# A change to a kernel

A Trainium2 kernel in Tile for eight cores. Each change is traced through the code before it is run; then its result is given, and at the end why.

## The inputs

From the reference program:

~~~python
D_MODEL = 1024
BATCH = 1
SEQ = 512
DEPTH = 2
CHUNK = 64
D_FF = 2816
SSD_WIDTH = D_MODEL // 2
SSD_HEAD_DIM = 64
SSD_HEADS = SSD_WIDTH // SSD_HEAD_DIM
SSD_GROUPS = 2
SSD_STATE = 64
SSD_CONV = 4
SSD_CONV_DIM = SSD_WIDTH + 2 * SSD_GROUPS * SSD_STATE
HG_WIDTH = D_MODEL - SSD_WIDTH
HG_HEADS = 8
HG_VAL_HEAD = HG_WIDTH // HG_HEADS
HG_KEY_HEAD = 64
HG_KEY_DIM = HG_HEADS * HG_KEY_HEAD
HG_CHUNK = 16
D_MIX = SSD_WIDTH + HG_WIDTH
D_PROJ = SSD_WIDTH + SSD_CONV_DIM + SSD_HEADS + 2 * HG_KEY_DIM + 2 * HG_WIDTH
NORM_EPS = 1e-6
kernel_name = "hymba_ssd_hgrn2_macaron_trunk"
_drawn_inputs = setup_float32
def setup_float32(seed: int = 0) -> dict:
    key = jax.random.key(0)
    ks = jax.random.split(key, 24)
    f32 = jnp.float32
    def nrm(k, shape, fan_in):
        return jax.random.normal(k, shape, f32) * (fan_in ** -0.5)
    def gain(k, shape):
        return 1.0 + 0.05 * jax.random.normal(k, shape, f32)
    u = jax.random.uniform(ks[11], (DEPTH, SSD_HEADS), f32)
    dt0 = jnp.exp(u * (jnp.log(0.1) - jnp.log(0.001)) + jnp.log(0.001))
    dt_bias = dt0 + jnp.log(-jnp.expm1(-dt0))
    return {
        "x": jax.random.normal(ks[0], (BATCH, SEQ, D_MODEL), f32),
        "ffn1_norm": gain(ks[1], (DEPTH, D_MODEL)),
        "ffn1_w_gate": nrm(ks[2], (DEPTH, D_MODEL, D_FF), D_MODEL),
        "ffn1_w_up": nrm(ks[3], (DEPTH, D_MODEL, D_FF), D_MODEL),
        "ffn1_w_down": nrm(ks[4], (DEPTH, D_FF, D_MODEL), D_FF),
        "mix_norm": gain(ks[5], (DEPTH, D_MODEL)),
        "w_in": nrm(ks[6], (DEPTH, D_MODEL, D_PROJ), D_MODEL),
        "ssd_conv_w": nrm(ks[7], (DEPTH, SSD_CONV, SSD_CONV_DIM), SSD_CONV),
        "ssd_conv_b": 0.02 * jax.random.normal(ks[8], (DEPTH, SSD_CONV_DIM), f32),
        "ssd_dt_bias": dt_bias,
        "ssd_a_log": jnp.log(jax.random.uniform(ks[9], (DEPTH, SSD_HEADS), f32, 1.0, 16.0)),
        "ssd_d": gain(ks[10], (DEPTH, SSD_HEADS)),
        "ssd_norm_w": gain(ks[12], (DEPTH, SSD_WIDTH)),
        "hg_lb_logits": 0.5 * jax.random.normal(ks[13], (DEPTH, HG_KEY_DIM), f32),
        "hg_norm_w": gain(ks[14], (DEPTH, HG_VAL_HEAD)),
        "w_out": nrm(ks[15], (DEPTH, D_MIX, D_MODEL), D_MIX),
        "ffn2_norm": gain(ks[16], (DEPTH, D_MODEL)),
        "ffn2_w_gate": nrm(ks[17], (DEPTH, D_MODEL, D_FF), D_MODEL),
        "ffn2_w_up": nrm(ks[18], (DEPTH, D_MODEL, D_FF), D_MODEL),
        "ffn2_w_down": nrm(ks[19], (DEPTH, D_FF, D_MODEL), D_FF),
        "final_norm": gain(ks[20], (D_MODEL,)),
    }
def setup_float32(seed=0):
    import zlib
    import numpy as np
    out = dict(_drawn_inputs(seed))
    spreads = {}
    factors = {'ssd_conv_b': 2.851}
    for name, (base, spread) in spreads.items():
        noise = np.random.default_rng([zlib.crc32(name.encode()), seed]).standard_normal(out[name].shape)
        drawn = base * np.exp(spread * noise) if base else spread * noise
        out[name] = __import__('jax').numpy.asarray(drawn.astype(out[name].dtype))
    for name, factor in factors.items():
        out[name] = (out[name] * factor).astype(out[name].dtype)
    return out
def setup_inputs():
    return {k: jnp.asarray(v).astype(jnp.bfloat16) for k, v in setup_float32(0).items()}
~~~

## The kernel

This version passes the check below.

~~~python
import numpy as np
import ml_dtypes
import concourse.bass as bass
from concourse import mybir
BF = mybir.dt.bfloat16
F32 = mybir.dt.float32
ACTF = mybir.ActivationFunctionType
ALU = mybir.AluOpType
EPS = 1e-6
SHARD = ("core_a", "core_b", "hbm")
NH = 2
HT = 512 // NH
TS = HT // 8
NB = HT // 128
FT = [(0, 128), (128, 128), (256, 96)]
C_HALF, C_TRI, C_STR, C_NEG, C_M16, C_NORM, C_CHK, C_ROWB = (0, 128, 256, 384, 512, 640, 704, 712)
C_N = 840
R_TA, R_TB, R_LB, R_YN, R_N = 0, 8, 16, 18, 34
def input_shard_spec():
    return {
        "ffn1_w_gate": (None, None, SHARD),
        "ffn1_w_up": (None, None, SHARD),
        "ffn1_w_down": (None, SHARD, None),
        "ffn2_w_gate": (None, None, SHARD),
        "ffn2_w_up": (None, None, SHARD),
        "ffn2_w_down": (None, SHARD, None),
    }
def _consts():
    c = np.zeros((128, C_N), np.float32)
    i = np.arange(128)
    c[:, C_HALF:C_HALF + 128] = 0.5 * np.eye(128)
    c[:, C_TRI:C_TRI + 128] = i[:, None] <= i[None, :]
    c[:, C_STR:C_STR + 128] = i[:, None] > i[None, :]
    c[:, C_NEG:C_NEG + 128] = -29952.0 * (i[:, None] > i[None, :])
    c[:, C_M16:C_M16 + 128] = (i[:, None] <= i[None, :]) & (i[:, None] // 16 == i[None, :] // 16)
    c[:64, C_NORM:C_NORM + 64] = 1.0 / 64
    c[64:, C_NORM:C_NORM + 64] = 1.0 / 256
    c[:, C_CHK:C_CHK + 8] = i[:, None] // 16 == np.arange(8)[None, :]
    c[[R_TB + 3, R_TB + 7], C_ROWB + 64:C_ROWB + 128] = 1.0
    return c.astype(ml_dtypes.bfloat16)
BIAS = {"F": 0.0, "M": 150.0, "T": 400.0, "U": 400.0}
class Op:
    def __init__(self, eng, fn, reads, writes, dur, lag=130):
        keys = lambda aps: {(ap.tensor.name, q) for ap in aps for q in range(ap.start_partition() // 64, (ap.start_partition() + ap.shape[0] + 63) // 64)}
        self.eng, self.fn, self.dur, self.lag = eng, fn, dur, 200 if eng == "P" else lag
        self.reads, self.writes = keys(reads), keys(writes)
class Lazy:
    def __init__(self, eng, name):
        self._eng, self._name = eng, name
    def __getattr__(self, meth):
        real, name = getattr(self._eng, meth), self._name
        def make(*a, **k):
            aps = [x for x in list(a) + list(k.values()) if isinstance(x, bass.AP)]
            n = 1
            for d in aps[0].shape[1:]:
                n *= d
            wide = n
            for x in aps[1:]:
                if "scan" in meth:
                    wide = 2 * n
            if name == "P":
                dur = max(16, 0.51 * n) * (4 if aps[-1].dtype == F32 else 1)
            elif name == "A":
                dur = 60 + 0.85 * n
            elif name == "G":
                dur = 60 + (0.87 if meth in ("memset", "tensor_copy") else 2.2) * n
            else:
                dur = 67 + (0.52 if meth == "tensor_scalar" else 1.04) * wide
            return Op(name, lambda: real(*a, **k), aps[1:] + ([aps[0]] if meth == "copy_predicated" else []), aps[:1], dur)
        return make
def kernel(tc, ins, outs):
    nc = tc.nc
    out = outs[0]
    V, A, P, SP, G = nc.vector, nc.scalar, nc.tensor, nc.sync, nc.gpsimd
    act = A.activation
    mm = P.matmul
    pid = nc.partition_id()
    grp = pid // 4
    groups = [list(range(8))]
    with tc.sbuf_pool(name="w", bufs=1) as wp, tc.sbuf_pool(name="k", bufs=2) as kp, \
            tc.psum_pool(name="ps", bufs=1) as pp:
        cst = wp.tile([128, C_N], BF, name="cst")
        rows = wp.tile([56, 128], BF, name="rows")
        rowb = wp.tile([R_N, 128], BF, name="rowb")
        xrow = wp.tile([64, 1024], BF, name="xrow")
        scb = wp.tile([128, 3, 2], BF, name="scb")
        identt = wp.tile([128, 128], BF, name="identt")
        ones1kt = wp.tile([128, 128], BF, name="ones1kt")
        onest = wp.tile([128, 64], BF, name="onest")
        onesf = wp.tile([128, 128], F32, name="onesf")
        epsc = wp.tile([128, 1], F32, name="epsc")
        ident, ones1k = identt[:], ones1kt[:]
        A.preload_act_table_set("natural_log_exp_and_others")
        cdram = nc.inline_tensor(_consts(), name="cst_tab")
        for h in range(NH):
            SP.dma_start(out=xrow[h * TS:(h + 1) * TS, :], in_=ins["x"][0, bass.ds(pid * TS + h * HT, TS), :])
        for n, nm in enumerate(("ffn1_norm", "mix_norm", "ffn2_norm")):
            A.dma_start(out=rows[n * 16:n * 16 + 16, :], in_=ins[nm][:, :].rearrange("l (k p) -> (l k) p", p=128))
        A.dma_start(out=rows[48:56, :], in_=ins["final_norm"][:].rearrange("(k p) -> k p", p=128))
        G.memset(identt[:], 0.0)
        G.affine_select(out=identt[:], in_=identt[:], compare_op=ALU.not_equal, fill=1.0, base=0,
                        pattern=[[-1, 128]], channel_multiplier=1)
        V.memset(ones1kt[:], 1.0 / 1024)
        V.memset(epsc[:], EPS)
        V.memset(onesf[:], 1.0)
        V.memset(onest[:], 1.0)
        brow = wp.tile([1, 2, 2, 128], BF, name="brow")
        oner = wp.tile([1, HT], BF, name="oner")
        V.memset(brow[:], 0.0)
        V.memset(oner[:], 1.0)
        Wgu, Wd, Wm, Wo = {}, {}, {}, {}
        todo = []
        pace = wp.tile([1, 4], BF, name="pace")
        def load(dst, src):
            todo.append((dst, src))
        def flush(n, gate=None):
            for _ in range(min(n, len(todo))):
                dst, src = todo.pop(0)
                if gate is not None:
                    SP.dma_start(out=pace[:], in_=gate)
                SP.dma_start(out=dst, in_=src)
        def load_ffn(l, n):
            g = wp.tile([128, 8, 704], BF, name=f"wgu{l}{n}")
            d = wp.tile([128, 3, 1024], BF, name=f"wd{l}{n}")
            wg = [ins[f"ffn{n}_w_{nm}"][l].rearrange("(k p) f -> p k f", p=128) for nm in ("gate", "up")]
            for j in range(2):
                for k in range(0, 8, 4):
                    load(g[:, k:k + 4, j * 352:j * 352 + 352], wg[j][:, k:k + 4, :])
            wd = ins[f"ffn{n}_w_down"]
            for k in range(2):
                load(d[:, k, :], wd[l, k * 128:k * 128 + 128, :])
            load(d[0:96, 2, :], wd[l, 256:352, :])
            Wgu[l, n], Wd[l, n] = g, d
        def load_mix(l):
            m = wp.tile([128, 8, 513], BF, name=f"wm{l}")
            w = ins["w_in"][l].rearrange("(k p) f -> p k f", p=128)
            cols = [(0, grp * 64 + 1024), (64, pid * 64 + 512), (128, grp * 64 + 1152), (192, pid * 64),
                    (256, pid * 64 + 2312), (320, pid * 64 + 1800), (384, pid * 64 + 2824), (448, pid * 64 + 1288)]
            for dst, src in cols:
                load(m[:, :, dst:dst + 64], w[:, :, bass.ds(src, 64)])
            load(m[:, :, 512:513], w[:, :, bass.ds(pid + 1280, 1)])
            Wm[l] = m
        def load_out(l):
            o = wp.tile([128, 8, 1024], BF, name=f"wo{l}", tag="wo")
            wo = ins["w_out"]
            for i, p0 in enumerate((64, 0)):
                w = wo[l, i * 512:i * 512 + 512, :].rearrange("(c p) n -> p c n", p=64)
                for c in range(0, 8, 4):
                    load(o[p0:p0 + 64, c:c + 4, :], w[:, c:c + 4, :])
            Wo[l] = o
        load_ffn(0, 1)
        flush(4)
        SP.dma_start(out=cst[:], in_=cdram[:, :])
        SP.dma_start(out=rowb[:], in_=cdram[0:R_N, C_ROWB:C_ROWB + 128])
        cw, cb = ins["ssd_conv_w"], ins["ssd_conv_b"]
        cwr = lambda s: cw[:, :, s].rearrange("l k c -> (l k) c")
        sB, sX, sC = bass.ds(grp * 64 + 512, 64), bass.ds(pid * 64, 64), bass.ds(grp * 64 + 640, 64)
        SP.dma_start(out=rowb[R_TA:R_TA + 8, 0:64], in_=cwr(sB))
        SP.dma_start(out=rowb[R_TA:R_TA + 8, 64:128], in_=cwr(sX))
        SP.dma_start(out=rowb[R_TB:R_TB + 8, 0:64], in_=cwr(sC))
        SP.dma_start(out=rowb[R_LB:R_LB + 2, 64:128], in_=ins["hg_lb_logits"][:, bass.ds(pid * 64, 64)])
        SP.dma_start(out=rowb[R_YN:R_YN + 16, 64:128], in_=ins["ssd_norm_w"][:, :].rearrange("l (c p) -> (l c) p", p=64))
        for l in range(2):
            SP.dma_start(out=rowb[R_YN + 8 * l:R_YN + 8 * l + 8, 0:64], in_=ins["hg_norm_w"][l:l + 1, :].to_broadcast([8, 64]))
        SP.dma_start(out=brow[0:1, :, 0, 0:64], in_=cb[:, sB].unsqueeze(0))
        SP.dma_start(out=brow[0:1, :, 0, 64:128], in_=cb[:, sX].unsqueeze(0))
        SP.dma_start(out=brow[0:1, :, 1, 0:64], in_=cb[:, sC].unsqueeze(0))
        for n, nm in enumerate(("ssd_a_log", "ssd_dt_bias", "ssd_d")):
            for l in range(2):
                SP.dma_start(out=scb[:, n, l:l + 1], in_=ins[nm][l:l + 1, bass.ds(pid, 1)].to_broadcast([128, 1]))
        load_mix(0)
        load_out(0)
        load_ffn(0, 2)
        load_ffn(1, 1)
        load_mix(1)
        half = cst[:, C_HALF:C_HALF + 128]
        tri = cst[:, C_TRI:C_TRI + 128]
        strict = cst[:, C_STR:C_STR + 128]
        negm = cst[:, C_NEG:C_NEG + 128]
        m16 = cst[:, C_M16:C_M16 + 128].bitcast(mybir.dt.uint16)
        chk = cst[:, C_CHK:C_CHK + 8]
        PB = {"F": 2, "M": 2, "B": 1}
        def psA(name, dt=F32, tag="M"):
            return pp.tile([128, 2, 256], dt, name=name, tag=tag, bufs=PB[tag])
        def psS(shape, name, dt=F32):
            return pp.tile(shape, dt, name=name, tag="S", bufs=2)
        def psR(shape, name, dt=F32):
            return pp.tile(shape, dt, name=name, tag="R", bufs=1)
        hrecv = [wp.tile([128, 8, 8, TS], BF, name=f"hrecv{h}") for h in range(NH)]
        precv = [wp.tile([128, 8, 8, TS], BF, name=f"precv{h}") for h in range(NH)]
        yrecv = [wp.tile([128, 8, TS], BF, name=f"yrecv{h}") for h in range(NH)]
        frecv = [wp.tile([128, 8, 256], BF, name=f"frecv{h}") for h in range(NH)]
        xT = [wp.tile([128, 8, TS], F32, name=f"xT{h}") for h in range(NH)]
        raw = [wp.tile([128, 2, 3 + 512], BF, name=f"raw{l}") for l in range(2)]
        SM = [wp.tile([128, NB, 128], BF, name=f"sm{i}") for i in range(NH)]
        for t in raw:
            G.memset(t[:, :, 0:3], 0.0)
        for t in SM:
            G.memset(t[:], 0.0)
        import contextlib
        stk = contextlib.ExitStack()
        stk.enter_context(tc.manual_schedule())
        shared = [t[:] for t in hrecv + precv + yrecv + frecv]
        with tc.collective(replica_groups=groups, shared_outs=shared, sems=2 + 4 * 3 * NH) as cc:
            nsem = [0]
            def exch_now(dst, src, **kw):
                s = cc.sems[nsem[0]]
                nsem[0] += 1
                inc = cc.remote_dma_broadcast_einops(dst, src, remote_sem=s, **kw)
                cc.wait_inc(s, inc, acquire=[dst])
            xps = psA("xps", BF)
            xp = xps[:].rearrange("p a b -> p (a b)").rearrange("p (k t) -> p k t", k=8)
            for k in range(8):
                P.transpose(xp[:, k, :], xrow[:, k * 128:(k + 1) * 128], ident[0:64, 0:64])
            for h in range(NH):
                V.tensor_copy(xT[h][:], xp[:, :, h * TS:(h + 1) * TS])
            tabp = psS([128, 56], "tabp", BF)
            tab = wp.tile([128, 56], F32, name="tab")
            P.transpose(tabp[:], rows[:], ident[0:56, 0:56])
            V.tensor_copy(tab[:], tabp[:])
            V, A, P, G = (Lazy(e, n) for e, n in ((nc.vector, "V"), (nc.scalar, "A"), (nc.tensor, "P"), (nc.gpsimd, "G")))
            act, mm = A.activation, P.matmul
            def exch(dst, src, **kw):
                return Op("G", lambda: exch_now(dst, src, **kw), [src], [dst], 100, 1300 if "rearrange" in kw and dst.shape[1] * dst.shape[2] <= 256 else 3400)
            def run(gen):
                for op in gen:
                    op.fn()
            def rsqrt_ms(dst, src, n0, n1):
                yield act(dst, src, ACTF.Ln, bias=epsc[n0:n1, 0:1])
                yield act(dst, dst, ACTF.Exp, scale=-0.5)
            def norm(h, widx, last=False):
                sq = kp.tile([128, 8, TS], BF, name="sq")
                yield act(sq[:], xT[h][:], ACTF.Square)
                xw = kp.tile([128, 8, TS], F32, name="xw")
                yield G.tensor_tensor(xw[:], xT[h][:], tab[:, widx * 8:widx * 8 + 8].unsqueeze(2).to_broadcast([128, 8, TS]), ALU.mult)
                st = psR([128, TS], "st")
                for k in range(8):
                    yield mm(st[:], lhsT=ones1k, rhs=sq[:, k, :], start=(k == 0), stop=(k == 7))
                rs = kp.tile([128, TS], F32, name="rs")
                yield from rsqrt_ms(rs[:], st[:], 0, 128)
                hs = kp.tile([128, 8, TS], BF, name="hs")
                yield V.tensor_tensor(hs[:], xw[:], rs[:].unsqueeze(1).to_broadcast([128, 8, TS]), ALU.mult)
                if not last:
                    yield exch(hrecv[h][:], hs[:], repeat="R p k t -> S p R k t")
                    return
                fo = kp.tile([128, 256], BF, name="fo")
                fp = psR([128, 1, 256], "fp", BF)
                for q in range(4):
                    for j in range(2):
                        yield P.transpose(fp[32 * q:32 * q + 32, 0, j * 128:j * 128 + 128], hs[:, 2 * q + j, :], ident,
                                    tile_position=(0, 32 * q))
                yield V.tensor_copy(fo[:], fp[:, 0, :])
                yield exch(frecv[h][:], fo[:], repeat="R p f -> S p R f")
                for q in range(4):
                    SP.dma_start(out=out[0, h * HT:(h + 1) * HT, q * 256:q * 256 + 256].rearrange("(r p) f -> p r f", p=TS),
                                 in_=frecv[h][32 * q:32 * q + 32])
            run(norm(0, 0))
            flush(3)
            run(norm(1, 0))
            flush(2)
            tb = wp.tile([128, R_N], F32, name="tb")
            diag = wp.tile([128, 2, 2, 4, 128], BF, name="diag")
            scf = wp.tile([128, 3, 2], F32, name="scf")
            acol = wp.tile([128, 2], F32, name="acol")
            diagD = wp.tile([128, 2, 64], BF, name="diagD")
            lbw = wp.tile([128, 8], F32, name="lbw")
            w = lambda i, n=1: lbw[64:128, i:i + n]
            lbc, lnoml = w(4), w(6)
            def setup_pe():
                V, A, P = nc.vector, nc.scalar, nc.tensor
                tbp = psS([128, R_N], "tbp", BF)
                P.transpose(tbp[:], rowb[:], ident[0:R_N, 0:R_N])
                V.tensor_copy(tb[:], tbp[:])
                for l in range(2):
                    for j in range(2):
                        for k in range(4):
                            c = (R_TA, R_TB)[j] + 4 * l + k
                            V.tensor_scalar(diag[:, l, j, k, :], ident, tb[:, c:c + 1], None, ALU.mult)
            def setup_act():
                V, act = nc.vector, nc.scalar.activation
                V.tensor_copy(scf[:], scb[:])
                act(acol[:], scf[:, 0, :], ACTF.Exp)
                V.tensor_scalar(acol[:], acol[:], -1.0, None, ALU.mult)
                V.memset(diagD[:], 0.0)
                for l in range(2):
                    V.tensor_scalar(diagD[64:128, l, :], ident[64:128, 64:128], scf[64:128, 2, l:l + 1], None, ALU.mult)
                L0, L1 = tb[64:128, R_LB:R_LB + 1], tb[64:128, R_LB + 1:R_LB + 2]
                V.tensor_tensor(w(0), L0, L1, ALU.max)
                V.tensor_tensor(w(1), L0, w(0), ALU.subtract)
                V.tensor_tensor(w(2), L1, w(0), ALU.subtract)
                act(w(1, 2), w(1, 2), ACTF.Exp)
                V.tensor_tensor(w(3), w(1), w(2), ALU.add)
                V.reciprocal(w(3), w(3))
                V.tensor_tensor(w(4), w(2), w(3), ALU.mult)
                V.tensor_tensor(w(5), w(1), w(3), ALU.mult)
                act(w(6), w(5), ACTF.Ln)
            def ffn(l, n, h):
                g, d = Wgu[l, n], Wd[l, n]
                hr = hrecv[h]
                a = kp.tile([128, 3, HT], BF, name="a")
                npace = 2 if (l, n, h) == (0, 1, 0) else 1
                def glu(fi, ps):
                    M = FT[fi][1]
                    e = kp.tile([128, HT], F32, name="e")
                    yield act(e[0:M], ps[0:M, 0, :], ACTF.Exp, scale=-1.0)
                    up = kp.tile([128, HT], BF, name="up")
                    yield act(up[0:M], ps[0:M, 1, :], ACTF.Copy)
                    gs = kp.tile([128, HT], F32, name="gs")
                    yield V.tensor_scalar(e[0:M], e[0:M], 1e18, None, ALU.min)
                    yield V.tensor_tensor(gs[0:M], up[0:M], ps[0:M, 0, :], ALU.mult)
                    yield act(e[0:M], e[0:M], ACTF.Ln, bias=1.0)
                    yield act(e[0:M], e[0:M], ACTF.Exp, scale=-1.0)
                    yield V.tensor_tensor(a[0:M, fi, :], gs[0:M], e[0:M], ALU.mult)
                    flush(npace, a[0:1, fi, 0:4])
                prev = None
                for fi, (f0, M) in enumerate(FT):
                    ps = psA("gu", tag="F")
                    for j in range(2):
                        for k in range(8):
                            yield mm(ps[0:M, j, :], lhsT=g[:, k, j * 352 + f0:j * 352 + f0 + M], rhs=hr[:, :, k, :],
                               start=(k == 0), stop=(k == 7))
                        if j == 0 and fi > 0:
                            yield from glu(fi - 1, prev)
                        if j == 1 and fi == 2:
                            yield from glu(fi, ps)
                    prev = ps
                snd = kp.tile([128, 8, 8, TS], BF, name="snd")
                dn = {}
                def down(q, fis):
                    if q not in dn:
                        dn[q] = psA("dn", tag="F")
                    for j in range(2):
                        dc = 2 * q + j
                        for fi in fis:
                            M = FT[fi][1]
                            yield mm(dn[q][:, j, :], lhsT=d[0:M, fi, dc * 128:dc * 128 + 128], rhs=a[0:M, fi, :],
                               start=(fi == 0 and j == 0), stop=(fi == 2 and j == 1))
                def evac(q):
                    for j in range(2):
                        dst = snd[:, :, 2 * q + j, :]
                        src = dn[q][:, j, :].rearrange("p (s t) -> p s t", s=8)
                        if j == 0:
                            yield V.tensor_copy(dst, src)
                        else:
                            yield act(dst, src, ACTF.Copy)
                    flush(npace, snd[0:1, 0, 2 * q + 1, 0:4])
                yield from down(0, (0, 1))
                yield from down(1, (0, 1))
                yield from down(0, (2,))
                yield from evac(0)
                yield from down(1, (2,))
                yield from evac(1)
                yield from down(2, (0, 1, 2))
                yield from evac(2)
                yield from down(3, (0, 1, 2))
                yield from evac(3)
                yield exch(precv[h][:], snd[:], rearrange="R p S k t -> S p R k t")
            def ffn_tail(h, widx, last=False):
                ps = psR([128, 8, TS], "red")
                for r in range(8):
                    yield mm(ps[:], lhsT=half, rhs=precv[h][:, r, :, :], start=(r == 0), stop=(r == 7))
                yield V.tensor_tensor(xT[h][:], xT[h][:], ps[:], ALU.add)
                yield from norm(h, widx, last)
            SS32 = [wp.tile([64, 64], F32, name=f"ss32_{l}") for l in range(2)]
            HS32 = [wp.tile([128, 64], F32, name=f"hs32_{l}") for l in range(2)]
            def mix(l, h):
                m, hr = Wm[l], hrecv[h]
                W = lambda nm, dt=F32, fr=HT: kp.tile([128, fr], dt, name=nm, bufs=1)
                if (l, h) == (0, 0):
                    setup_act()
                def proj(ps, j, c0):
                    for k in range(8):
                        yield mm(ps[:, j, :], lhsT=m[:, k, c0 + j * 128:c0 + j * 128 + 128], rhs=hr[:, :, k, :],
                           start=(k == 0), stop=(k == 7))
                psb = psA("pb", tag="B")
                eb = kp.tile([128, 2, HT], F32, name="eb", bufs=1)
                ef, egq = eb[64:128, 0, :], eb[:, 1, :]
                f = psb[64:128, 0, :]
                KV = W("KV", BF)
                yield from proj(psb, 0, 256)
                yield act(ef, f, ACTF.Exp, scale=-1.0)
                yield V.tensor_scalar(ef, ef, 1e18, None, ALU.min)
                yield from proj(psb, 1, 256)
                l1T = W("l1T"); l1 = l1T[64:128]
                yield act(l1, ef, ACTF.Ln, bias=1.0)
                if l == 1:
                    l2T = W("l2T"); l2 = l2T[64:128]
                    yield act(l2, ef, ACTF.Ln, bias=1.0, scale=lbc)
                yield act(egq, psb[:, 1, :], ACTF.Exp, scale=-1.0)
                tT = W("tT"); t = tT[64:128]
                yield V.tensor_tensor(t, l1, f, ALU.add)
                psa = psA("pa")
                rw = raw[l]
                r0 = 3 + HT * h
                yield from proj(psa, 0, 0)
                yield V.tensor_scalar(egq, egq, 1e18, None, ALU.min)
                yield act(KV[0:64, :], psb[0:64, 0, :], ACTF.Copy)
                BT = W("BT"); B = BT[64:128]
                for b in range(NB):
                    s_ = slice(b * 128, b * 128 + 128)
                    if l == 0:
                        yield V.tensor_tensor_scan(B[:, s_], onesf[64:128, :], l1[:, s_], 0.0, ALU.mult, ALU.subtract)
                    else:
                        yield V.tensor_tensor_scan(B[:, s_], l2[:, s_], l1[:, s_], 0.0, ALU.add, ALU.subtract)
                yield act(egq, egq, ACTF.Ln, bias=1.0)
                yield act(rw[:, 0, r0:r0 + HT], psa[:, 0, :], ACTF.Copy)
                yield from proj(psa, 1, 0)
                yield act(rw[:, 1, r0:r0 + HT], psa[:, 1, :], ACTF.Copy)
                yield act(egq, egq, ACTF.Exp, scale=-1.0)
                Bc = B.rearrange("p (c i) -> p c i", i=16)
                B4 = B.rearrange("p (b c i) -> p b c i", c=8, i=16)
                bmT = W("bmT"); bm = bmT[64:128]
                yield V.tensor_tensor(bm.rearrange("p (c i) -> p c i", i=16), Bc,
                                Bc[:, :, 7:8].to_broadcast([64, HT // 16, 16]), ALU.subtract)
                RT = kp.tile([128, NB, 8], F32, name="RT"); R = RT[64:128]
                yield V.tensor_tensor(R[:, :, 0:7], B4[:, :, 1:8, 7], B4[:, :, 0:7, 7], ALU.subtract)
                yield V.tensor_tensor(R[:, :, 7], B4[:, :, 7, 15], B4[:, :, 7, 7], ALU.subtract)
                yield V.tensor_tensor(t, t, bm, ALU.add)
                psr = psS([1, HT], "psr")
                for k in range(8):
                    yield mm(psr[:], lhsT=m[:, k, 512:513], rhs=hr[:, :, k, :], start=(k == 0), stop=(k == 7))
                dtr = kp.tile([1, HT], F32, name="dtr")
                keT = W("keT", BF); ke = keT[64:128]
                yield act(ke, t, ACTF.Exp, scale=-1.0, **({"bias": lnoml} if l == 1 else {}))
                yield act(R, R, ACTF.Exp)
                yield act(dtr[:], psr[:], ACTF.Copy)
                yield V.tensor_tensor(KV[64:128, :].rearrange("p (c i) -> p c i", i=16),
                                ke.rearrange("p (c i) -> p c i", i=16),
                                R.rearrange("p b c -> p (b c)").unsqueeze(2).to_broadcast([64, HT // 16, 16]), ALU.mult)
                RR = kp.tile([128, NB, 64, 8], F32, name="RR", bufs=1)
                yield G.tensor_copy(RR[64:128], R.unsqueeze(2).to_broadcast([64, NB, 64, 8]))
                yield G.memset(RR[64:128, :, :, 0:1], 0.0)
                psc = psA("pc")
                for j in range(2):
                    yield mm(psc[:, j, :], lhsT=brow[0:1, l, j, :], rhs=oner[:], start=True, stop=False)
                    for k in range(4):
                        yield mm(psc[:, j, :], lhsT=diag[:, l, j, k, :], rhs=rw[:, j, r0 - 3 + k:r0 - 3 + k + HT],
                           start=False, stop=(k == 3))
                ec = kp.tile([128, 2, HT], F32, name="ec", bufs=1)
                e1T = W("e1T"); e1 = e1T[64:128]
                yield act(e1, bm, ACTF.Exp)
                yield act(ec[:], psc[:], ACTF.Exp, scale=-1.0)
                sgq = W("sgq", BF)
                yield V.tensor_tensor(sgq[:], egq, psb[:, 1, :], ALU.mult)
                q = sgq[64:128]
                qeT = W("qeT", BF); qe = qeT[64:128]
                yield V.tensor_tensor(qe, e1, q, ALU.mult)
                psd = psS([128, NB], "psd")
                for b in range(NB):
                    yield mm(psd[:, b:b + 1], lhsT=dtr[0:1, b * 128:b * 128 + 128], rhs=onesf[0:1, 0:1], start=True, stop=True)
                dts = kp.tile([128, 8, NB], F32, name="dts")
                D = lambda i: dts[:, i, :]
                yield V.tensor_scalar(D(0), psd[:], scf[:, 1, l:l + 1], None, ALU.add)
                tpk = psS([128, NB, 128], "tpk", BF)
                for b in range(NB):
                    yield P.transpose(tpk[:, b, :], KV[:, b * 128:b * 128 + 128], ident)
                vk = kp.tile([128, NB, 128], BF, name="vk", bufs=1)
                yield act(vk[:], tpk[:], ACTF.Copy)
                yield V.scalar_tensor_tensor(D(1), D(0), -1.0, D(0), ALU.mult, ALU.min)
                yield act(D(2), D(1), ACTF.Exp)
                yield act(D(2), D(2), ACTF.Ln, bias=1.0)
                yield V.tensor_scalar(ec[:], ec[:], 1e18, None, ALU.min)
                Ve = kp.tile([128, NB, 64, 8], BF, name="Ve", bufs=1)
                for b in range(NB):
                    yield (V if b == 0 else G).tensor_tensor(Ve[:, b], vk[:, b, 0:64].unsqueeze(2).to_broadcast([128, 64, 8]),
                                                       chk.unsqueeze(1).to_broadcast([128, 64, 8]), ALU.mult)
                yield act(ec[:], ec[:], ACTF.Ln, bias=1.0)
                scp = psS([128, NB, 128], "scp")
                for b in range(NB):
                    s_ = slice(b * 128, b * 128 + 128)
                    yield mm(scp[:, b, :], lhsT=ke[:, s_], rhs=qe[:, s_], start=True, stop=True)
                sm = SM[h]
                yield V.copy_predicated(sm[:], m16.unsqueeze(1).to_broadcast([128, NB, 128]), scp[:])
                yield V.scalar_tensor_tensor(D(3), D(0), 0.0, D(2), ALU.max, ALU.add)
                yield V.tensor_scalar(D(4), D(3), acol[:, l:l + 1], None, ALU.mult)
                hib = kp.tile([128, NB], BF, name="hib")
                yield V.tensor_copy(hib[:], D(4))
                yield V.tensor_tensor(D(5), D(4), hib[:], ALU.subtract)
                yield act(ec[:], ec[:], ACTF.Exp, scale=-1.0)
                U = [psA("U0", tag="B"), psA("U1")]
                U = [u[:].rearrange("p a b -> p (a b)") for u in U]
                ST = kp.tile([128, NB, 64, 8], BF, name="ST", bufs=1)
                def scan(b):
                    yield mm(U[b][64:128, :], lhsT=vk[:, b, 64:128], rhs=Ve[:, b], start=True, stop=True)
                    yield V.tensor_tensor_scan(ST[64:128, b].rearrange("p v c -> p (v c)"), RR[64:128, b].rearrange("p v c -> p (v c)"),
                                         U[b][64:128, :], 0.0, ALU.mult, ALU.add)
                yield from scan(0)
                Tt = kp.tile([128, 2, NB, 128], BF, name="Tt", bufs=1)
                for b in range(NB):
                    yield act(Tt[:, 0, b, :], tri, ACTF.Copy, scale=D(4)[:, b:b + 1])
                    yield act(Tt[:, 1, b, :], tri, ACTF.Copy, scale=D(5)[:, b:b + 1])
                sab = kp.tile([128, 2, HT], BF, name="sab")
                yield V.tensor_tensor(sab[:], ec[:], psc[:], ALU.mult)
                eBT = W("eBT"); eB = eBT[64:128]
                yield act(eB, B, ACTF.Exp)
                sd = psA("sd")
                T2 = lambda i: Tt[:, i].rearrange("p b t -> p (b t)")
                yield mm(sd[:, 0, :], lhsT=strict, rhs=T2(0), start=True, stop=False)
                yield mm(sd[:, 0, :], lhsT=strict, rhs=T2(1), start=False, stop=False)
                yield mm(sd[:, 0, :], lhsT=ident, rhs=negm.unsqueeze(1).to_broadcast([128, NB, 128]), start=False, stop=True)
                yield mm(sd[0:64, 1, :], lhsT=onest[:], rhs=T2(0), start=True, stop=False)
                yield mm(sd[0:64, 1, :], lhsT=onest[:], rhs=T2(1), start=False, stop=True)
                Lm = kp.tile([128, NB, 128], F32, name="Lm", bufs=1)
                yield act(Lm[:].rearrange("p b t -> p (b t)"), sd[:, 0, :], ACTF.Exp)
                Ea = kp.tile([64, NB, 128], F32, name="Ea", bufs=1)
                yield act(Ea[:].rearrange("p b t -> p (b t)"), sd[0:64, 1, :], ACTF.Exp)
                qBT = W("qBT", BF); qB = qBT[64:128]
                yield G.tensor_tensor(qB, eB, q, ALU.mult)
                yield from scan(1)
                cbp = psS([128, NB, 128], "cbp")
                for b in range(NB):
                    s_ = slice(b * 128, b * 128 + 128)
                    yield mm(cbp[:, b, :], lhsT=sab[0:64, 0, s_], rhs=sab[0:64, 1, s_], start=True, stop=True)
                Gm = kp.tile([128, NB, 128], BF, name="Gm", bufs=1)
                yield V.tensor_tensor(Gm[:], Lm[:], cbp[:], ALU.mult)
                tps = psS([128, NB, 128], "tps", BF)
                for b in range(NB):
                    yield P.transpose(tps[:, b, :], sab[:, 0, b * 128:b * 128 + 128], ident)
                Bx = kp.tile([128, NB, 128], BF, name="Bx", bufs=1)
                yield V.tensor_tensor(Bx[:, :, 0:64], tps[:, :, 0:64], Lm[:, :, 127:128].to_broadcast([128, NB, 64]), ALU.mult)
                yield V.tensor_tensor(Bx[:, :, 64:128], tps[:, :, 64:128], D(3).unsqueeze(2).to_broadcast([128, NB, 64]), ALU.mult)
                CE = kp.tile([64, NB, 128], BF, name="CE", bufs=1)
                yield G.tensor_tensor(CE[:].rearrange("p b t -> p (b t)"), Ea[:].rearrange("p b t -> p (b t)"), sab[0:64, 1, :], ALU.mult)
                O = psA("O", tag="B")[:, 0, :]
                Hn = HS32[l][64:128]
                def inner_h(b):
                    first = (h == 0 and b == 0)
                    s_ = slice(b * 128, b * 128 + 128)
                    Oh = O[0:64, s_]
                    yield mm(Oh, lhsT=vk[:, b, 0:64], rhs=sm[:, b, :], start=True, stop=False)
                    if not first:
                        yield mm(Oh, lhsT=Hb[l][64:128, :], rhs=qB[:, s_], start=False, stop=False)
                    for c in range(1, 8):
                        c_ = slice(b * 128 + c * 16, b * 128 + c * 16 + 16)
                        yield mm(O[0:64, c_], lhsT=ST[64:128, b, :, c - 1], rhs=qe[:, c_], start=False, stop=(c == 7))
                    if first:
                        yield V.tensor_copy(Hn, ST[64:128, b, :, 7])
                    else:
                        yield V.scalar_tensor_tensor(Hn, Hn, eB[:, b * 128 + 127:b * 128 + 128], ST[64:128, b, :, 7], ALU.mult, ALU.add)
                    Hb[l] = kp.tile([128, 64], BF, name="Hb")
                    yield act(Hb[l][64:128], Hn, ACTF.Copy)
                def inner_s(b, cp):
                    first = (h == 0 and b == 0)
                    s_ = slice(b * 128, b * 128 + 128)
                    Oy = O[64:128, s_]
                    yield mm(Oy, lhsT=Bx[:, b, 64:128], rhs=Gm[:, b, :], start=True, stop=False)
                    yield mm(Oy, lhsT=diagD[:, l, :], rhs=sab[:, 0, s_], start=False, stop=first)
                    if not first:
                        yield mm(Oy, lhsT=Sb[l][:], rhs=CE[:, b, :], start=False, stop=True)
                    if first:
                        yield V.tensor_copy(SS32[l][:], cp[:, b, :])
                    else:
                        yield V.scalar_tensor_tensor(SS32[l][:], SS32[l][:], Ea[:, b, 127:128], cp[:, b, :], ALU.mult, ALU.add)
                    Sb[l] = kp.tile([64, 64], BF, name="Sb")
                    yield act(Sb[l][:], SS32[l][:], ACTF.Copy)
                yield from inner_h(0)
                cp = psS([64, NB, 64], "cp")
                for b in range(NB):
                    yield mm(cp[:, b, :], lhsT=Bx[:, b, 0:64], rhs=Bx[:, b, 64:128], start=True, stop=True)
                yield from inner_s(0, cp)
                yield from inner_h(1)
                yield from inner_s(1, cp)
                osq = kp.tile([64, HT], BF, name="osq", bufs=1)
                yield act(osq[:], O[0:64, :], ACTF.Square)
                ys = kp.tile([128, HT], BF, name="ys")
                yield V.tensor_tensor(ys[64:128, :], O[64:128, :], sab[64:128, 1, :], ALU.mult)
                og = kp.tile([64, HT], F32, name="og", bufs=1)
                yield V.tensor_tensor(og[:], O[0:64, :], sgq[0:64, :], ALU.mult)
                hst = psS([64, HT], "hst")
                yield mm(hst[:], lhsT=cst[0:64, C_NORM:C_NORM + 64], rhs=osq[:], start=True, stop=True)
                hrs = kp.tile([64, HT], F32, name="hrs", bufs=1)
                yield from rsqrt_ms(hrs[:], hst[:], 0, 64)
                yield V.tensor_tensor(ys[0:64, :], og[:], hrs[:], ALU.mult)
                yield exch(yrecv[h][:], ys[:].rearrange("p (s t) -> p s t", s=8), rearrange="R p S t -> S p R t")
            Sb, Hb = {}, {}
            def mix_tail(l, h, widx):
                yr = yrecv[h]
                ysq = kp.tile([128, 8, TS], BF, name="ysq")
                yield act(ysq[64:128], yr[64:128], ACTF.Square)
                yst = psR([128, 2, TS], "yst")
                for j in range(4):
                    yield mm(yst[64:128], lhsT=cst[64:128, C_NORM:C_NORM + 64],
                       rhs=ysq[64:128].rearrange("p (g j) t -> p g j t", g=2)[:, :, j, :], start=(j == 0), stop=(j == 3))
                yw = kp.tile([128, 8, TS], BF, name="yw")
                c = R_YN + 8 * l
                yield V.tensor_tensor(yw[:], yr[:], tb[:, c:c + 8].unsqueeze(2).to_broadcast([128, 8, TS]), ALU.mult)
                yrs = kp.tile([128, 2, TS], F32, name="yrs")
                yield from rsqrt_ms(yrs[64:128], yst[64:128], 64, 128)
                for g in range(2):
                    yield V.tensor_tensor(yw[64:128, 4 * g:4 * g + 4, :], yw[64:128, 4 * g:4 * g + 4, :],
                                    yrs[64:128, g, :].unsqueeze(1).to_broadcast([64, 4, TS]), ALU.mult)
                ps = psR([128, 8, TS], "red")
                for dc in range(8):
                    for c in range(8):
                        yield mm(ps[:, dc, :], lhsT=Wo[l][:, c, dc * 128:dc * 128 + 128], rhs=yw[:, c, :], start=(c == 0), stop=(c == 7))
                yield V.tensor_tensor(xT[h][:], xT[h][:], ps[:], ALU.add)
                if l == 0 and h == NH - 1:
                    load_out(1)
                    load_ffn(1, 2)
                yield from norm(h, widx)
            def stream(h):
                for l in range(2):
                    yield from ffn(l, 1, h)
                    yield from ffn_tail(h, 2 + l)
                    yield from mix(l, h)
                    yield from mix_tail(l, h, 4 + l)
                    yield from ffn(l, 2, h)
                    yield from ffn_tail(h, (1 if l == 0 else 6), last=(l == 1))
            def stage(h):
                for l in range(2):
                    for nm, gen in (("F", ffn(l, 1, h)), ("T", ffn_tail(h, 2 + l)), ("M", mix(l, h)),
                                    ("U", mix_tail(l, h, 4 + l)), ("F", ffn(l, 2, h)),
                                    ("T", ffn_tail(h, (1 if l == 0 else 6), last=(l == 1)))):
                        yield nm, gen
            eng = {"P": 0.0, "V": 0.0, "A": 0.0, "G": 0.0}
            wrote, used, last = {}, {}, {}
            def start(op):
                t = eng[op.eng]
                for key in op.reads:
                    if not (op.eng == "P" and last.get(key) == "P"):
                        t = max(t, wrote.get(key, 0.0))
                for key in op.writes:
                    if not (op.eng == "P" and last.get(key) == "P"):
                        t = max(t, wrote.get(key, 0.0))
                    t = max(t, used.get(key, 0.0))
                return t
            def issue(op):
                t = start(op)
                eng[op.eng] = t + op.dur
                done = t + op.dur + op.lag
                for key in op.reads:
                    used[key] = max(used.get(key, 0.0), t + op.dur + 60)
                for key in op.writes:
                    wrote[key], last[key] = done, op.eng
                op.fn()
            stages = [stage(h) for h in range(NH)]
            cur, head, holder = [None] * NH, [None] * NH, {}
            lock = {"F": "F", "M": "M", "T": "T", "U": "T"}
            def advance(h):
                while True:
                    if cur[h] is None:
                        cur[h] = next(stages[h], None)
                        if cur[h] is None:
                            head[h] = None
                            return
                        head[h] = "lock"
                    nm, gen = cur[h]
                    if head[h] == "lock":
                        if holder.get(lock[nm], h) != h:
                            return
                        holder[lock[nm]] = h
                    head[h] = next(gen, None)
                    if head[h] is not None:
                        return
                    del holder[lock[nm]]
                    cur[h] = None
            begun = 0
            for h in range(NH):
                advance(h)
            while any(x is not None for x in head):
                for h in range(NH):
                    if head[h] == "lock":
                        advance(h)
                est = [(start(x) - BIAS[cur[h][0]], cur[h][0] == "F", h) for h, x in enumerate(head) if isinstance(x, Op)]
                h = min(est)[2]
                issue(head[h])
                advance(h)
                begun += 1
                if begun == 16:
                    setup_pe()
        stk.close()
~~~

## The check

Each version is built for the chip and then run in the instruction-level simulator with its race detector on. The run must end, and the outputs must be finite and agree with the reference within bounds. A version can fail by a data race, a semaphore race, a deadlock, NaN or inf, wrong values, a read of memory that it has not written, or a refusal by the build. The simulator fills memory that was never written with NaN and refuses most reads of bytes that still belong to an earlier tile. Tile gives a tile its slot at its first write; tiles of one tag take their slots in the order in which the code first writes them, while other ready work may be reordered; a deadlock over slots is found when the kernel is built.

## Change 1, to the kernel above

~~~diff
--- before.py
+++ after.py
@@ -150,7 +150,7 @@
             Wo[l] = o
         load_ffn(0, 1)
         flush(4)
-        SP.dma_start(out=cst[:], in_=cdram[:, :])
+        load(cst[:], cdram[:, :])
         SP.dma_start(out=rowb[:], in_=cdram[0:R_N, C_ROWB:C_ROWB + 128])
         cw, cb = ins["ssd_conv_w"], ins["ssd_conv_b"]
         cwr = lambda s: cw[:, :, s].rearrange("l k c -> (l k) c")
@@ -240,6 +240,9 @@
                 yield from rsqrt_ms(rs[:], st[:], 0, 128)
                 hs = kp.tile([128, 8, TS], BF, name="hs")
                 yield V.tensor_tensor(hs[:], xw[:], rs[:].unsqueeze(1).to_broadcast([128, 8, TS]), ALU.mult)
+                if widx == 0 and h == 0:
+                    flush(1, hs[0:1, 0, 0:4])
+                    flush(3)
                 if not last:
                     yield exch(hrecv[h][:], hs[:], repeat="R p k t -> S p R k t")
                     return
@@ -255,7 +258,6 @@
                     SP.dma_start(out=out[0, h * HT:(h + 1) * HT, q * 256:q * 256 + 256].rearrange("(r p) f -> p r f", p=TS),
                                  in_=frecv[h][32 * q:32 * q + 32])
             run(norm(0, 0))
-            flush(3)
             run(norm(1, 0))
             flush(2)
             tb = wp.tile([128, R_N], F32, name="tb")
@@ -419,7 +421,7 @@
                 psr = psS([1, HT], "psr")
                 for k in range(8):
                     yield mm(psr[:], lhsT=m[:, k, 512:513], rhs=hr[:, :, k, :], start=(k == 0), stop=(k == 7))
-                dtr = kp.tile([1, HT], F32, name="dtr")
+                dtr = kp.tile([1, HT], F32, name="dtr", bufs=1)
                 keT = W("keT", BF); ke = keT[64:128]
                 yield act(ke, t, ACTF.Exp, scale=-1.0, **({"bias": lnoml} if l == 1 else {}))
                 yield act(R, R, ACTF.Exp)
@@ -598,14 +600,6 @@
                     load_out(1)
                     load_ffn(1, 2)
                 yield from norm(h, widx)
-            def stream(h):
-                for l in range(2):
-                    yield from ffn(l, 1, h)
-                    yield from ffn_tail(h, 2 + l)
-                    yield from mix(l, h)
-                    yield from mix_tail(l, h, 4 + l)
-                    yield from ffn(l, 2, h)
-                    yield from ffn_tail(h, (1 if l == 0 else 6), last=(l == 1))
             def stage(h):
                 for l in range(2):
                     for nm, gen in (("F", ffn(l, 1, h)), ("T", ffn_tail(h, 2 + l)), ("M", mix(l, h)),
~~~

### Trace

1. The diff, hunk by hunk.
 - Hunk 1: `SP.dma_start(out=cst[:], in_=cdram[:, :])` becomes `load(cst[:], cdram[:, :])`. The write of `cst` ([128, 840] BF) moves into the `todo` list.
 - Hunk 2: inside `norm`, for `widx == 0 and h == 0`, `flush(1, hs[0:1, 0, 0:4])` and `flush(3)` are added. They touch `pace`, `hs` and four `todo` entries.
 - Hunk 3: the `flush(3)` between `run(norm(0, 0))` and `run(norm(1, 0))` goes.
 - Hunk 4: `dtr` goes from the pool default of 2 slots to `bufs=1` (1024 bytes a partition).
 - Hunk 5: the generator `stream` is deleted.

2. Contents of `todo`. `load_ffn(0, 1)` appends 4 entries for `g` (two `j`, `k` = 0 and 4), then 2 for `d[:, k, :]`, then `d[0:96, 2, :]`: 7 in all. `flush(4)` pops the four `g` pieces, so 3 `d` pieces remain. The new line then appends `cst` as the fourth entry. After it come `load_mix(0)` (8 columns plus the single one, 9), `load_out(0)` (4), `load_ffn(0, 2)` (7), `load_ffn(1, 1)` (7) and `load_mix(1)` (9).

3. Is `cst` written in program order before anything reads it? `half`, `tri`, `strict`, `negm`, `m16` and `chk` are only access patterns built by slicing, with no instruction attached. Readers are `lhsT=half` in `ffn_tail`; `chk`, `m16`, `tri`, `strict`, `negm` and `cst[0:64, C_NORM:...]` in `mix`; and `cst[64:128, C_NORM:...]` in `mix_tail`. The transposes before the first norm use `ident`, which is `identt`, made by `G.memset` and `affine_select`. `norm` uses `ones1k`, `epsc` and `tab`. `setup_pe` uses `ident` and `rowb`. `setup_act` uses `scb`, `tb` and `ident`.
 The new pops in `norm(0, 0)`: `flush(1, ...)` takes `d` piece 0; `flush(3)` takes `d` piece 1, `d` piece 2 and `cst`. Thus the DMA into all 128 x 840 elements is recorded during `run(norm(0, 0))`, before any stage generator issues an op. The first reader, `ffn_tail` of stream 0, comes later, and Tile gives it the wait on that write.

4. Do the constants in `rowb` depend on `cst` having been loaded? `SP.dma_start(out=rowb[:], in_=cdram[0:R_N, C_ROWB:C_ROWB + 128])` reads the DRAM table and not the SBUF tile. It is unchanged, and the later partial overwrites of `rowb` still follow it in the code.

5. Does the shift of the queue starve a later weight? Before, 3 pops removed the three `d` pieces. Now 4 pops remove three `d` pieces and `cst`. In both versions the following `flush(2)` takes the first two columns of `load_mix(0)`, leaving 7 mix entries. In `ffn(0, 1, 0)` `npace` is 2; three `glu` calls pop 6 and four `evac` calls pop 8, so 14 entries go: 7 mix, 4 out, and 3 of `load_ffn(0, 2)`. `mix(0, 0)` therefore still finds `Wm[0]` fully written. From there on the list is entry for entry the old one, so the middle and last pops, including `load_out(1)` and `load_ffn(1, 2)`, are unaffected. The scheduler's estimates also stay put, since `flush` creates no `Op`.

6. Are the three `d` pieces still present before `down` reads them? They are popped in `run(norm(0, 0))`, and `down` runs in the stages. `d[96:128, 2, :]` is never loaded, but `lhsT=d[0:M, fi, ...]` uses `M` = 96 for `fi` = 2.

7. The gate. `SP.dma_start(out=pace[:], in_=gate)` now reads `hs[0:1, 0, 0:4]`: shape [1, 4], BF, against `pace` [1, 4] BF. No cast is involved, which the Trainium skill ties to GpSimd-issued DMAs; source and destination are both SBUF. Was `hs` written by then? `run` does `for op in gen: op.fn()`, so the generator resumes past `yield V.tensor_tensor(hs[:], ...)` only after that instruction has been emitted. The flush lies after that yield, hence the read follows the write and carries a wait on VectorE.

8. Could the waiting SP queue form a cycle? The pace DMA makes SP wait for VectorE's `hs`. That depends on `xw` (GpSimd, needing `tab` and `xT`), on `rs` (ScalarE from PE's `st`), and through them on `xrow` and `rows`. `xrow` is loaded on SP long before the pace DMA; `rows` is issued by ScalarE. Nothing behind the pace DMA on SP (the `d` pieces, `cst`, mix columns) feeds `norm(0, 0)`. No remote arrival feeds it either, as the first `exch` comes after the flush. `norm(1, 0)` needs `xT[1]` and `tab`, both already produced. The wait always ends.

9. `pace` is rewritten by the next gated flush, in `glu`, which is a write after a write on one tile. Two DMAs on one queue are not ordered by the queue, as the Trainium skill says in "DMA: Bandwidth & Descriptors"; the order must come from a completion semaphore. Tile records the second write against the first and inserts that wait. The first write completes without depending on anything later.

10. `hs` gains a reader. The tag has 2 slots: `norm(0, 0)` takes one, `norm(1, 0)` the other, and the later `hs`, in an `ffn_tail`, that takes the first one's slot must wait for the pace DMA as well as the exchange's read of the first. The pace DMA sits early on SP and finishes by step 8, so the slot is freed. The pace DMA and the broadcast in `exch` both only read `hs`, so they do not conflict.

11. Does the condition fire more than once? `norm` is called with `widx` 0 only in the two initial runs; the other values are 2, 3, 4, 5, 1 and 6. `h == 0` keeps one of those two.

12. `dtr` with one slot. Written by `act(dtr[:], psr[:], ACTF.Copy)`, read by the two `psd` matmuls (`b` = 0, 1) that take `dtr[0:1, ...]`. Can the `mix` of stream 1 create its `dtr` between that write and those reads? `lock` maps "M" to its own lock; `advance` returns while `holder` names the other stream, and `del holder[...]` runs only after the generator is exhausted. Thus all `psd` matmuls of one `mix` are emitted before the next `mix` writes `dtr`. Four tiles in turn ((0,0), (0,1), (1,0), (1,1), in lock order) share one slot, each first write waiting on PE reads already earlier in the program. The wait points backward, so no slot cycle arises. SBUF use shrinks by 1024 bytes a partition.

13. `stream` removed: `stages = [stage(h) for h in range(NH)]` is what runs, and no printed line calls `stream`. No wait or instruction leaves with it.

14. PSUM, collective semaphores (`cc.sems` indices follow `exch_now` calls, whose number and order are the same) and matmul start flags are untouched.

15. Weighing: the riskiest new access is the late write of `cst`, met first by `lhsT=half` in `ffn_tail`. It is closed by `flush(3)` inside `norm(0, 0)`, whose third pop is `cst`. The single `dtr` slot is closed by the M lock. No fault was found, and the forecast is that the version passes.

Verdict before the run: it passes the check (chance of passing: 95 in 100).

### Result

The version passed the check.

## Why change 1 passed

A near version failed with a data race:

~~~text
concourse.bass_interp.WorkerRaceCondition: Worker process crashed during simulation: 2 (exit code 1), 3 (exit code 1), 4 (exit code 1), 5 (exit code 1), 6 (exit code 1), 7 (exit code 1), 8 (exit code 1)
Worker 2 raised bass_rust.RaceCondition: Multi-core race on hrecv0_170: prior op issued by core 1, current op issued by core 0 (detected on core 1)
WRITE(hrecv0_170) without proper synchronization with prior op READ(hrecv0_170) that updates DMAHW3_88 to 64, but this WRITE only waited on DMAHW3_88 >= 48. The prior op is SDMA packets on HWDGE queue of SP (qSPDynamicHW) engines 0,1,2,3 (#23 on engine 0).
[cut]
~~~

From that version to this one:

~~~diff
--- before.py
+++ after.py
@@ -241,4 +241,7 @@
                 hs = kp.tile([128, 8, TS], BF, name="hs")
                 yield V.tensor_tensor(hs[:], xw[:], rs[:].unsqueeze(1).to_broadcast([128, 8, TS]), ALU.mult)
+                if widx == 0 and h == 0:
+                    flush(1, hs[0:1, 0, 0:4])
+                    flush(3)
                 if not last:
                     yield exch(hrecv[h][:], hs[:], repeat="R p k t -> S p R k t")
@@ -256,6 +259,4 @@
                                  in_=frecv[h][32 * q:32 * q + 32])
             run(norm(0, 0))
-            flush(1, hrecv[0][0:1, 0, 0, 0:4])
-            flush(3)
             run(norm(1, 0))
             flush(2)
~~~

The gate's source was the weak point. `flush(1, hs[0:1, 0, 0:4])` makes the paced SP DMA read `hs`, a `kp` tile outside `shared`. Only this core rewrites it, and the next write to that slot is a local VectorE write that Tile holds behind the read.

The near version read `hrecv[0][0:1, 0, 0, 0:4]`, a buffer that every core's `exch(hrecv[h][:], hs[:], repeat=...)` pushes into. The message says core 0's WRITE met core 1's READ from SP's HWDGE queue, having waited only for DMAHW3_88 >= 48 where the read brings 64. That gate is the near version's only SP read of `hrecv[0]`, and four elements fit its "engines 0,1,2,3"; the READ is therefore this gate's. The gate itself waits for the first push through `acquire=[dst]`, so the WRITE is a later push, and the next one into `hrecv[0]` is that of `ffn_tail(0, 2)`.

Core 1's matmul reads of `hrecv[0]` precede its `snd`, which core 0 must receive in `precv[0]` before that push. The gate feeds only `pace`, so no such chain carries its completion. `cc.wait_inc(s, inc, acquire=[dst])` does not supply one: it makes this core's later accesses of `dst` wait for the pushes to arrive, and it never holds a peer's push until a local read is done. Nor did the loads queued behind the gate on SP carry its completion to core 0: that WRITE had only waited on DMAHW3_88 >= 48.

The deciding rule comes from the message and the code: a peer's write into a shared buffer must be ordered after every earlier local read of the bytes that it overwrites.

On a chip. No chip run of this version is shown, and a pass in the simulator leaves that open.

The trace in hindsight. Steps 7, 8 and 10 decided it: the gate reads `hs` after its write, nothing behind it on SP feeds `norm(0, 0)`, and the `hs` that next takes its slot waits for the read. Recounted: 7 entries less 4 leaves 3, plus `cst` makes 4; the gated pop and `flush(3)` take them; `flush(2)` leaves 7 of 9 mix entries; 6 plus 8 pops make 14; `dtr` sheds 1024 bytes a partition. The weighing in step 15 named the late write of `cst` and passed over the difference between a local gate source and one of the `shared` buffers, so the risk that the near version met is closed only locally, in step 10. The pass settles, for the simulator, the doubts about the `dtr` slot and the `cst` load.

To carry over. When a DMA is paced by reading a tile, check whether peers write that tile: a read of a shared receive buffer needs its own completion carried to the peers before their next push, whereas a local tile needs only Tile's own wait.
